# Widened row pitch for the fp32r activation planes (x, FFN hidden, late x), with matching changes to FFN indexing, the diff-attention V projection and SBUF padding

A Trainium2 kernel in Tile, reviewed for correctness before it was run.

## The reference

~~~python
import math
import jax, jax.numpy as jnp
from jax import lax
import numpy as np
D_MODEL = 1024
BATCH = 1
SEQ = 256
DEPTH = 2
CHUNK = 64
N_META = 16
Q_BLOCK = 128
N_MIXERS = 3
NEG_INF = -1e30
REL_BUCKETS = 32
REL_MAX_DIST = 128
REL_HEADS = 16
D_FF = 2816
A_HEADS = 8
A_HD = 64
A_VD = 2 * A_HD
B_HEADS = 16
B_Q_RANK = 256
B_KV_RANK = 256
B_VD = 64
IDX_HEADS = 8
IDX_DIM = 64
TOPK_MAX = 256
C_Q_HEADS = 16
C_KV_HEADS = 2
C_GROUP = C_Q_HEADS // C_KV_HEADS
C_HD = 64
WINDOW = 128
WINDOW_CHUNKS = -(-WINDOW // CHUNK)
C_BEHIND = WINDOW_CHUNKS * CHUNK
kernel_name = "chunked_hybrid_diff_dsa_swa_macaron"
def _rms_norm(x, g=None, eps=1e-6):
    xf = x.astype(jnp.float32)
    y = xf * lax.rsqrt(jnp.mean(xf * xf, axis=-1, keepdims=True) + eps)
    if g is not None:
        y = y * g.astype(jnp.float32)
    return y.astype(x.dtype)
def _swiglu(x, wi, wo):
    a, b = jnp.split(x @ wi, 2, axis=-1)
    return (jax.nn.silu(a) * b) @ wo
def _chunk_id(p):
    return jnp.where(p < N_META, 0, 1 + (p - N_META) // CHUNK)
def _rel_bucket(rel):
    half = REL_BUCKETS // 2
    max_exact = half // 2
    n = jnp.abs(rel)
    large = max_exact + (jnp.log(jnp.maximum(n, 1).astype(jnp.float32) / max_exact)
                         / math.log(REL_MAX_DIST / max_exact) * (half - max_exact)).astype(jnp.int32)
    large = jnp.minimum(large, half - 1)
    return jnp.where(rel > 0, half, 0) + jnp.where(n < max_exact, n, large)
def _rel_bias(rel_bias, rel):
    return rel_bias[_rel_bucket(rel)]
def _to_blocks(a):
    b, s = a.shape[:2]
    return jnp.moveaxis(a.reshape(b, s // Q_BLOCK, Q_BLOCK, *a.shape[2:]), 1, 0)
def _from_blocks(a):
    nb, b = a.shape[:2]
    return jnp.moveaxis(a, 0, 1).reshape(b, nb * Q_BLOCK, *a.shape[3:])
def _diff_attention(h, pos, cid, w_in, qk_norm, lam, subln, lambda_init, rel_bias):
    bsz, t, _ = h.shape
    q, k, v = jnp.split(h @ w_in, [2 * A_HEADS * A_HD, 4 * A_HEADS * A_HD], axis=-1)
    q = _rms_norm(q.reshape(bsz, t, A_HEADS, 2, A_HD), qk_norm[0])
    k = _rms_norm(k.reshape(bsz, t, A_HEADS, 2, A_HD), qk_norm[1])
    v = v.reshape(bsz, t, A_HEADS, A_VD)
    lf = lam.astype(jnp.float32)
    lam_full = jnp.exp(jnp.dot(lf[0], lf[1])) - jnp.exp(jnp.dot(lf[2], lf[3])) + lambda_init
    scale = A_HD ** -0.5
    def block(qb, qpos):
        nq = qpos.shape[0]
        bias = _rel_bias(rel_bias, pos[None, :] - qpos[:, None])
        bias = bias.reshape(nq, t, 2, A_HEADS).transpose(2, 3, 0, 1)
        logits = jnp.einsum("bqhmd,bkhmd->bmhqk", qb, k).astype(jnp.float32) * scale + bias
        visible = cid[None, :] <= _chunk_id(qpos)[:, None]
        p = jax.nn.softmax(jnp.where(visible, logits, NEG_INF), axis=-1)
        pd = p[:, 0] - lam_full * p[:, 1]
        return jnp.einsum("bhqk,bkhe->bqhe", pd.astype(v.dtype), v)
    o_meta = block(q[:, :N_META], pos[:N_META])
    o_real = _from_blocks(lax.map(lambda a: block(*a),
                                  (_to_blocks(q[:, N_META:]), pos[N_META:].reshape(-1, Q_BLOCK))))
    o = jnp.concatenate([o_meta, o_real], axis=1)
    o = _rms_norm(o, subln) * (1.0 - lambda_init)
    return o.reshape(bsz, t, A_HEADS * A_VD)
def _dsa_attention(h, pos, cid, w_in, latent_norm, w_uq, q_norm, w_uv, rel_bias, k_sel):
    bsz, t, _ = h.shape
    c_q, c_kv, k_idx, w_idx = jnp.split(
        h @ w_in, [B_Q_RANK, B_Q_RANK + B_KV_RANK, B_Q_RANK + B_KV_RANK + IDX_DIM], axis=-1)
    c_q = _rms_norm(c_q, latent_norm[0])
    c_kv = _rms_norm(c_kv, latent_norm[1])
    q_abs, q_idx = jnp.split(c_q @ w_uq, [B_HEADS * B_KV_RANK], axis=-1)
    q_abs = _rms_norm(q_abs.reshape(bsz, t, B_HEADS, B_KV_RANK), q_norm)
    q_idx = q_idx.reshape(bsz, t, IDX_HEADS, IDX_DIM)
    k_idx = _rms_norm(k_idx)
    w_idx = w_idx * IDX_HEADS ** -0.5
    gather = jax.vmap(lambda src, idx: src[idx])
    def block(qa, qi, wi, qpos):
        cid_q = _chunk_id(qpos)
        act = jax.nn.relu(jnp.einsum("bqhd,bsd->bqhs", qi, k_idx) * IDX_DIM ** -0.5)
        score = jnp.einsum("bqh,bqhs->bqs", wi, act).astype(jnp.float32)
        score = jnp.where(cid[None, :] <= cid_q[:, None], score, NEG_INF)
        _, sel = lax.top_k(score, k_sel)
        kv = gather(c_kv, sel)
        valid = cid[sel] <= cid_q[None, :, None]
        bias = _rel_bias(rel_bias, pos[sel] - qpos[None, :, None])
        logits = (jnp.einsum("bqhr,bqkr->bqhk", qa, kv).astype(jnp.float32) * B_KV_RANK ** -0.5
                  + jnp.swapaxes(bias, -1, -2))
        p = jax.nn.softmax(jnp.where(valid[:, :, None, :], logits, NEG_INF), axis=-1)
        o_lat = jnp.einsum("bqhk,bqkr->bqhr", p.astype(kv.dtype), kv)
        o = jnp.einsum("bqhr,hrd->bqhd", o_lat, w_uv)
        return o.reshape(o.shape[0], o.shape[1], B_HEADS * B_VD)
    o_meta = block(q_abs[:, :N_META], q_idx[:, :N_META], w_idx[:, :N_META], pos[:N_META])
    o_real = _from_blocks(lax.map(lambda a: block(*a),
                                  (_to_blocks(q_abs[:, N_META:]), _to_blocks(q_idx[:, N_META:]),
                                   _to_blocks(w_idx[:, N_META:]), pos[N_META:].reshape(-1, Q_BLOCK))))
    return jnp.concatenate([o_meta, o_real], axis=1)
def _swa_attention(h, w_in, qk_norm, sinks, rel_bias):
    bsz, t, _ = h.shape
    q, k, v = jnp.split(h @ w_in, [C_Q_HEADS * C_HD, (C_Q_HEADS + C_KV_HEADS) * C_HD], axis=-1)
    q = _rms_norm(q.reshape(bsz, t, C_Q_HEADS, C_HD), qk_norm[0])
    k = _rms_norm(k.reshape(bsz, t, C_KV_HEADS, C_HD), qk_norm[1])
    v = v.reshape(bsz, t, C_KV_HEADS, C_HD)
    sink = sinks.astype(jnp.float32).reshape(C_KV_HEADS, C_GROUP, 1, 1)
    def attend(qb, kb, vb, qpos, kpos, visible):
        nq, nk = qb.shape[1], kb.shape[1]
        bias = _rel_bias(rel_bias, kpos[None, :] - qpos[:, None])
        bias = bias.transpose(2, 0, 1).reshape(C_KV_HEADS, C_GROUP, nq, nk)
        qg = qb.reshape(bsz, nq, C_KV_HEADS, C_GROUP, C_HD)
        logits = jnp.einsum("bqgjd,bkgd->bgjqk", qg, kb).astype(jnp.float32) * C_HD ** -0.5 + bias
        logits = jnp.where(visible, logits, NEG_INF)
        logits = jnp.concatenate([logits, jnp.broadcast_to(sink, logits.shape[:-1] + (1,))], axis=-1)
        p = jax.nn.softmax(logits, axis=-1)[..., :-1]
        o = jnp.einsum("bgjqk,bkgd->bqgjd", p.astype(vb.dtype), vb)
        return o.reshape(bsz, nq, C_Q_HEADS * C_HD)
    meta_pos = jnp.arange(N_META)
    o_meta = attend(q[:, :N_META], k[:, :N_META], v[:, :N_META], meta_pos, meta_pos,
                    jnp.ones((N_META, N_META), dtype=bool))
    pad = ((0, 0), (C_BEHIND, 0), (0, 0), (0, 0))
    k_pad = jnp.pad(k[:, N_META:], pad)
    v_pad = jnp.pad(v[:, N_META:], pad)
    band = Q_BLOCK + C_BEHIND
    def real_block(qb, blk):
        start = blk * Q_BLOCK
        fq = start + jnp.arange(Q_BLOCK)
        fk = start - C_BEHIND + jnp.arange(band)
        kb = jnp.concatenate([k[:, :N_META], lax.dynamic_slice_in_dim(k_pad, start, band, axis=1)], axis=1)
        vb = jnp.concatenate([v[:, :N_META], lax.dynamic_slice_in_dim(v_pad, start, band, axis=1)], axis=1)
        cq, ck = fq // CHUNK, fk // CHUNK
        in_window = ((fk[None, :] >= 0) & (ck[None, :] <= cq[:, None])
                     & (ck[None, :] >= cq[:, None] - WINDOW_CHUNKS))
        visible = jnp.concatenate([jnp.ones((Q_BLOCK, N_META), dtype=bool), in_window], axis=1)
        kpos = jnp.concatenate([meta_pos, N_META + fk])
        return attend(qb, kb, vb, N_META + fq, kpos, visible)
    nblk = (t - N_META) // Q_BLOCK
    o_real = _from_blocks(lax.map(lambda a: real_block(*a), (_to_blocks(q[:, N_META:]), jnp.arange(nblk))))
    return jnp.concatenate([o_meta, o_real], axis=1)
def setup_inputs(seed: int = 0) -> dict:
    key = jax.random.key(seed)
    ks = iter(jax.random.split(key, 32))
    f32 = jnp.float32
    n_a = len(range(0, DEPTH, N_MIXERS))
    n_b = len(range(1, DEPTH, N_MIXERS))
    n_c = len(range(2, DEPTH, N_MIXERS))
    def w(shape, fan_in):
        return jax.random.normal(next(ks), shape, f32) * fan_in ** -0.5
    def gain(shape):
        return 1.0 + 0.05 * jax.random.normal(next(ks), shape, f32)
    def rnd(shape, s):
        return s * jax.random.normal(next(ks), shape, f32)
    return {
        "x": jax.random.normal(next(ks), (BATCH, SEQ, D_MODEL), f32),
        "meta_tokens": rnd((N_META, D_MODEL), 1.0),
        "rel_bias": rnd((REL_BUCKETS, REL_HEADS), 0.5),
        "ln_ffn1": gain((DEPTH, D_MODEL)),
        "ffn1_wi": w((DEPTH, D_MODEL, 2 * D_FF), D_MODEL),
        "ffn1_wo": w((DEPTH, D_FF, D_MODEL), D_FF),
        "ln_mix": gain((DEPTH, D_MODEL)),
        "w_out": w((DEPTH, D_MODEL, D_MODEL), D_MODEL),
        "ln_ffn2": gain((DEPTH, D_MODEL)),
        "ffn2_wi": w((DEPTH, D_MODEL, 2 * D_FF), D_MODEL),
        "ffn2_wo": w((DEPTH, D_FF, D_MODEL), D_FF),
        "a_w_in": w((n_a, D_MODEL, 4 * A_HEADS * A_HD + A_HEADS * A_VD), D_MODEL),
        "a_qk_norm": gain((n_a, 2, A_HD)),
        "a_lambda": rnd((n_a, 4, A_HD), 0.1),
        "a_subln": gain((n_a, A_VD)),
        "b_w_in": w((n_b, D_MODEL, B_Q_RANK + B_KV_RANK + IDX_DIM + IDX_HEADS), D_MODEL),
        "b_latent_norm": gain((n_b, 2, B_KV_RANK)),
        "b_w_uq": w((n_b, B_Q_RANK, B_HEADS * B_KV_RANK + IDX_HEADS * IDX_DIM), B_Q_RANK),
        "b_q_norm": gain((n_b, B_KV_RANK)),
        "b_w_uv": w((n_b, B_HEADS, B_KV_RANK, B_VD), B_KV_RANK),
        "c_w_in": w((n_c, D_MODEL, (C_Q_HEADS + 2 * C_KV_HEADS) * C_HD), D_MODEL),
        "c_qk_norm": gain((n_c, 2, C_HD)),
        "c_sinks": rnd((n_c, C_Q_HEADS), 0.5),
    }
def reference(x, meta_tokens, rel_bias, ln_ffn1, ffn1_wi, ffn1_wo, ln_mix, w_out, ln_ffn2, ffn2_wi,
              ffn2_wo, a_w_in, a_qk_norm, a_lambda, a_subln, b_w_in, b_latent_norm, b_w_uq, b_q_norm,
              b_w_uv, c_w_in, c_qk_norm, c_sinks):
    bsz, s, d = x.shape
    k_sel = min(TOPK_MAX, s // 4)
    t = N_META + s
    pos = jnp.arange(t)
    cid = _chunk_id(pos)
    h = jnp.concatenate([jnp.broadcast_to(meta_tokens.astype(x.dtype), (bsz, N_META, d)), x], axis=1)
    for layer in range(DEPTH):
        h = h + 0.5 * _swiglu(_rms_norm(h, ln_ffn1[layer]), ffn1_wi[layer], ffn1_wo[layer])
        hn = _rms_norm(h, ln_mix[layer])
        kind, j = layer % N_MIXERS, layer // N_MIXERS
        if kind == 0:
            lambda_init = 0.8 - 0.6 * math.exp(-0.3 * layer)
            mix = _diff_attention(hn, pos, cid, a_w_in[j], a_qk_norm[j], a_lambda[j], a_subln[j],
                                  lambda_init, rel_bias)
        elif kind == 1:
            mix = _dsa_attention(hn, pos, cid, b_w_in[j], b_latent_norm[j], b_w_uq[j], b_q_norm[j],
                                 b_w_uv[j], rel_bias, k_sel)
        else:
            mix = _swa_attention(hn, c_w_in[j], c_qk_norm[j], c_sinks[j], rel_bias)
        h = h + mix @ w_out[layer]
        h = h + 0.5 * _swiglu(_rms_norm(h, ln_ffn2[layer]), ffn2_wi[layer], ffn2_wo[layer])
    return h[:, N_META:]
_drawn_inputs = setup_inputs
def setup_inputs(seed=0):
    import zlib
    import numpy as np
    out = dict(_drawn_inputs(seed))
    spreads = {}
    factors = {'a_lambda': 2.92, 'b_q_norm': 8.0}
    for name, (base, spread) in spreads.items():
        noise = np.random.default_rng([zlib.crc32(name.encode()), seed]).standard_normal(out[name].shape)
        drawn = base * np.exp(spread * noise) if base else spread * noise
        out[name] = __import__('jax').numpy.asarray(drawn.astype(out[name].dtype))
    for name, factor in factors.items():
        out[name] = (out[name] * factor).astype(out[name].dtype)
    return out
~~~

## The kernel before

This version passed the check below.

Parts that the change does not touch are left out, as marked.

~~~python
from contextlib import ExitStack
import numpy as np
import concourse.bass as bass
import concourse.bacc as bacc
import concourse.tile as tile
from concourse import act_sets
from concourse import mybir
from concourse.bass_utils import run_bass_kernel_spmd
F32 = mybir.dt.float32
F32R = mybir.dt.float32r
BF = mybir.dt.bfloat16
AF = mybir.ActivationFunctionType
OP = mybir.AluOpType
AX = mybir.AxisListType
PSUM = bass.MemoryType.PSUM
DRAM = bass.MemoryType.DRAM
D = 1024
KT = D // 128
SEQ = 256
NM = 16
T = NM + SEQ
DFF = 2816
FT = DFF // 128
EPS = 1e-6
NEG = -1e30
GONE = -3e38
LAMBDA_INIT = 0.2
AH = 8
BH = 16
IH = 8
NREL = 399
CH = 2048
WARM = 8
RAW = 3
PIECES = {1: 4, 2: 2}
LN_EXP = act_sets.set_names().index("natural_log_exp_and_others")
def weight_plan():
    plan = []
    for l in range(2):
        plan += [("w_ffn1_wi", l * FT + j, 2048) for j in range(FT)]
        plan += [("w_ffn1_wo", l * 16 + j, 1408) for j in range(16)]
        if l == 0:
            for h in range(AH):
                plan += [("w_qk", h, 2048), ("w_v", h, 1024)]
        else:
            plan += [("w_bq", 0, 2048), ("w_bi", 0, 1024), ("w_bkv", 0, 2048), ("w_uqi", 0, 1024)]
            plan += [("w_uqa", j, 2048) for j in range(4)] + [("w_uv", 0, 2048)]
        plan += [("w_out", l * 4 + j, 2048) for j in range(4)]
        plan += [("w_ffn2_wi", l * FT + j, 2048) for j in range(FT)]
        plan += [("w_ffn2_wo", l * 16 + j, 1408) for j in range(16)]
    return plan
def trunk(ctx, tc, d, out):
    nc = tc.nc
    PE, ACT, DVE, POOL = nc.tensor, nc.scalar, nc.vector, nc.gpsimd
    const = ctx.enter_context(tc.tile_pool(name="const", bufs=1))
    wraw = ctx.enter_context(tc.tile_pool(name="wraw", bufs=RAW))
    whi = ctx.enter_context(tc.tile_pool(name="whi", bufs=4))
    wlo = ctx.enter_context(tc.tile_pool(name="wlo", bufs=3))
    small = ctx.enter_context(tc.tile_pool(name="small", bufs=2))
    dram = ctx.enter_context(tc.tile_pool(name="dram", bufs=1, space=DRAM))
    ps = ctx.enter_context(tc.tile_pool(name="ps", bufs=1, space=PSUM))
    def psa():
        return ps.tile([128, 512], F32, name="pa", bufs=3)
    def psb():
        return ps.tile([128, 512], F32, name="pb", bufs=3)
    def psc():
        return ps.tile([128, 512], F32, name="pc", bufs=2)
    plan = weight_plan()
    class Stream:
        def __init__(self):
            self.raw, self.h, self.l, self.nd, self.nhi, self.nlo, self.at = {}, {}, {}, 0, 0, 0, -1
        def dma(self, upto):
            while self.nd < min(upto, len(plan)):
                i = self.nd
                name, idx, n = plan[i]
                r = wraw.tile([128, CH], F32, name="wr")
# ... lines 77 to 84 left out
        def hi(self, n=4):
            while self.nhi < min(self.at + 1 + n, len(plan)):
                i = self.nhi
                name, _, m = plan[i]
                w = whi.tile([128, CH], F32R, name="wh")
                p = self.pieces(i)
                for s in range(p):
                    c = slice(s * m // p, (s + 1) * m // p)
                    if name == "w_v":
                        DVE.tensor_copy(w[:, c], self.raw[i][:, c])
                    else:
                        ACT.copy(w[:, c], self.raw[i][:, c])
                self.h[i] = w
                self.nhi += 1
        def lo(self, n=3):
            while self.nlo < min(self.at + 1 + n, len(plan)):
# ... lines 101 to 104 left out
                w = wlo.tile([128, CH], F32R, name="wl")
                r = self.raw.pop(i)
                if plan[i][0] == "w_uv":
                    self.uv = r
                p = self.pieces(i)
                for s in range(p):
                    c = slice(s * m // p, (s + 1) * m // p)
                    DVE.tensor_tensor(w[:, c], r[:, c], self.h[i].bitcast(F32)[:, c], OP.subtract)
                self.l[i] = w
                self.nlo += 1
                self.dma(self.nlo + RAW)
        def next(self):
            self.at += 1
            return self.h.pop(self.at), self.l.pop(self.at)
        def ahead(self):
            self.lo()
# ... lines 121 to 123 left out
    def after(a, b):
        tc.add_manual_dep(a.ins, b.ins.name,
# ... lines 126 to 134 left out
    with tc.tile_pool(name="warm", bufs=1) as wp:
        warm = wp.tile([128, 512], BF, name="warm")
# ... lines 137 to 140 left out
    h = const.tile([128, KT, T], F32, name="h")
    gn = const.tile([128, 80], F32, name="gn")
    r0 = wraw.tile([128, CH], F32, name="wr")
# ... lines 144 to 150 left out
    cst = const.tile([128, 256], F32, name="cst")
# ... lines 152 to 154 left out
    oncep = once.enter_context(tc.tile_pool(name="once", bufs=1))
    lamt = oncep.tile([128, 256], F32, name="lamt")
    nc.gpsimd.dma_start(lamt, bass.AP(tensor=d["lam"].tensor, offset=d["lam"].offset,
                                      ap=[[0, 128], [1, 256]]))
    rbt = oncep.tile([32, 16], F32, name="rbt")
    nc.gpsimd.dma_start(rbt, d["rel_bias"])
    oht = oncep.tile([32, 400], F32, name="oht")
    nc.gpsimd.dma_start(oht, d["onehot"])
    ones_d = const.tile([128, 128], F32, name="ones_d")
    POOL.memset(ones_d, 1.0 / D)
    epst = const.tile([128, 1], F32, name="epst")
    POOL.memset(epst, EPS)
    epsq = const.tile([128, 1], F32, name="epsq")
    POOL.memset(epsq, 256 * EPS)
    def ln(i):
        return lambda k: gn[:, 8 * i + k:8 * i + k + 1]
    X = dict(h=const.tile([128, KT, T], F32R, name="xh"), l=const.tile([128, KT, T], F32R, name="xl"))
    acc = const.tile([128, T], F32, name="acc")
    R = const.tile([128, T], F32, name="R")
    def split(hi, lo, src):
        ACT.copy(hi, src)
        DVE.tensor_tensor(lo, src, hi.bitcast(F32), OP.subtract)
    def prep_x(k, g, c0=0):
        c = slice(c0, T)
        xh, xl = X["h"], X["l"]
        ACT.activation(xh[:, k, c], h[:, k, c], AF.Copy, scale=g(k))
        DVE.scalar_tensor_tensor(xl[:, k, c], h[:, k, c], g(k), xh.bitcast(F32)[:, k, c],
                                 op0=OP.mult, op1=OP.subtract)
    def prep_s(k, c0=0):
        c = slice(c0, T)
        if k == 0:
            ACT.activation(acc[:, c], h[:, k, c], AF.Square)
        else:
            sq = small.tile([128, T], F32, name="sq")
            ACT.activation(sq[:, c], h[:, k, c], AF.Square)
            DVE.tensor_tensor(acc[:, c], acc[:, c], sq[:, c], OP.add)
    def rsqrt(dst, src, t=None, load=None, eps=epst):
        p = src.shape[0]
        i = ACT.activation(dst, src, AF.Ln, bias=eps[0:p])
        if load is not None:
            after(i, load)
        ACT.activation(dst, dst, AF.Exp, scale=-0.5)
        if t is not None:
            DVE.tensor_tensor(t, dst, dst, OP.mult)
            DVE.scalar_tensor_tensor(t, src, EPS, t, op0=OP.add, op1=OP.mult)
            DVE.tensor_scalar(t, t, -0.5, 1.5, op0=OP.mult, op1=OP.add)
            DVE.tensor_tensor(dst, dst, t, OP.mult)
    def rstd(psum_tile, c0=0):
        c = slice(c0, T)
        PE.matmul(psum_tile[:, c], ones_d, acc[:, c], start=True, stop=True)
        load = log_exp_tables()
        t = small.tile([128, T], F32, name="sq")
        rsqrt(R[:, c], psum_tile[:, c], t[:, c], load)
    def mm3(ps, wh, wl, bh, bl, start, stop):
        PE.matmul(ps, wh, bh, start=start, stop=False)
        PE.matmul(ps, wh, bl, start=False, stop=False)
        PE.matmul(ps, wl, bh, start=False, stop=stop)
    wh0 = whi.tile([128, CH], F32R, name="wh")
    wl0 = wlo.tile([128, CH], F32R, name="wl")
    for k in range(KT):
        c = slice(256 * k, 256 * k + 256)
        prep_x(k, ln(0))
        ACT.copy(wh0[:, c], r0[:, c])
        DVE.tensor_tensor(wl0[:, c], r0[:, c], wh0.bitcast(F32)[:, c], OP.subtract)
    ws.h[0], ws.l[0] = wh0, wl0
    ws.nhi = ws.nlo = 1
# ... lines 221 to 223 left out
    ws.hi(3)
    for k in range(KT):
        prep_s(k)
    W = const.tile([128, 16, T], F32, name="W")
    def build_bias(ps):
        PE.matmul(ps[0:16, 0:400], rbt, oht, start=True, stop=True)
        f = oncep.tile([16, 400], F32, name="frel")
        ACT.copy(f, ps[0:16, 0:400])
        fd = dram.tile([16, 16, 400], F32, name="fd")
        nc.gpsimd.dma_start(fd, f[:, None, :].to_broadcast([16, 16, 400]))
        for a in range(8):
            src = bass.AP(tensor=fd.tensor, offset=fd.offset + 127 - 16 * a,
                          ap=[[399, 16], [6400, 16], [1, T]])
            nc.gpsimd.dma_start(W[16 * a:16 * a + 16], src)
        POOL.memset(W[0:64, :, 208:T], NEG)
    def evac_h(mt, ps, half, g, c0):
        c = slice(c0, T)
        if half:
            DVE.scalar_tensor_tensor(h[:, mt, c], ps[:, c], 0.5, h[:, mt, c], op0=OP.mult, op1=OP.add)
        else:
            DVE.tensor_tensor(h[:, mt, c], ps[:, c], h[:, mt, c], OP.add)
        if g is None:
            nc.sync.dma_start(out[:, mt, :], h[:, mt, c])
        else:
            prep_x(mt, g, c0)
            prep_s(mt, c0)
    def ffn(g_next, c0=0, extra=None, first=0):
        c = slice(c0, T)
        with tc.tile_pool(name="act", bufs=1) as actp, tc.tile_pool(name="ev", bufs=2) as ev:
            ah = actp.tile([128, FT, T], F32R, name="ah")
            al = actp.tile([128, FT, T], F32R, name="al")
            ub = {}
            def act_lo(j):
                DVE.tensor_tensor(al[:, j, c], ub.pop(j)[:, c], ah.bitcast(F32)[:, j, c], OP.subtract)
            def evac(j, pa, pb):
                t = ev.tile([128, T], F32, name="t")
                s = ev.tile([128, T], F32, name="s")
                b = ev.tile([128, T], F32, name="b")
                DVE.tensor_tensor(t[:, c], pa[:, c], R[:, c], OP.mult)
                last_silu.append(ACT.activation(s[:, c], t[:, c], AF.Silu))
                DVE.tensor_tensor(b[:, c], pb[:, c], R[:, c], OP.mult)
                ws.ahead()
                if j:
                    act_lo(j - 1)
                DVE.tensor_tensor(b[:, c], s[:, c], b[:, c], OP.mult)
                ACT.copy(ah[:, j, c], b[:, c])
                ub[j] = b
            pairs = {}
            for j in range(FT):
                wh, wl = ws.next()
                pa, pb = psa(), psb()
                for k in range(KT):
                    for m, ps in ((0, pa), (1, pb)):
                        s = slice((2 * k + m) * 128, (2 * k + m + 1) * 128)
                        mm3(ps[:, c], wh[:, s], wl[:, s], X["h"][:, k, c], X["l"][:, k, c],
                            k == 0, k == KT - 1)
                pairs[j] = pa, pb
                if j == first:
                    rstd(psc(), c0)
                    if extra:
                        extra(psc())
                if j >= first:
                    for i in sorted(pairs):
                        evac(i, *pairs.pop(i))
            act_lo(FT - 1)
            for mt in range(KT):
                ps = psc()
                for half in range(2):
                    wh, wl = ws.next()
                    for kk in range(11):
                        f = half * 11 + kk
                        s = slice(kk * 128, kk * 128 + 128)
                        mm3(ps[:, c], wh[:, s], wl[:, s], ah[:, f, c], al[:, f, c], f == 0, f == FT - 1)
                    if half == 0:
                        ws.ahead()
                evac_h(mt, ps, True, g_next, c0)
                ws.ahead()
    def diff_attention():
        with tc.tile_pool(name="da", bufs=2) as da, tc.tile_pool(name="dp", bufs=1) as dp:
            ones_v = dp.tile([128, 128], F32, name="ones_v")
            POOL.memset(ones_v, 1.0 / 128)
            blk_r = dp.tile([128, 128], F32R, name="blk_r")
            POOL.tensor_copy(blk_r, blk64)
            dots = dp.tile([128, 8], F32, name="dots")
            scr = dp.tile([128, 64], F32, name="scr")
            nlam = dp.tile([128, 1], F32, name="nlam")
            gk = dp.tile([128, 2], F32, name="gk")
            oh = dp.tile([128, AH, T], F32R, name="oh")
            ol = dp.tile([128, AH, T], F32R, name="ol")
            vpad, vts, mpad, pds = [], [], [], []
            for i in range(2):
                v = dp.tile([128, 384], F32, name=f"vpad{i}")
                POOL.memset(v[:, T:384], 0.0)
                vpad.append(v)
                m = dp.tile([128, 128], F32, name=f"mpad{i}")
                POOL.memset(m, 0.0)
                mpad.append(m)
                p = dp.tile([128, 2, 384], F32, name=f"pd{i}")
                POOL.memset(p[:, 0, 144:256], 0.0)
                POOL.memset(p[:, 1, 272:384], 0.0)
                pds.append(p)
            st = {}
            def setup():
                for i in range(2):
# ... lines 328 to 331 left out
                DVE.scalar_tensor_tensor(nlam, dots[:, 3:4], -LAMBDA_INIT, dots[:, 2:3],
                                         op0=OP.add, op1=OP.subtract)
                DVE.tensor_tensor(gk[:, 0:1], gn[:, 48:49], gn[:, 49:50], OP.mult)
                DVE.tensor_scalar(gk[:, 0:1], gk[:, 0:1], 0.125, None, op0=OP.mult)
                DVE.tensor_scalar(gk[:, 1:2], gn[:, 50:51], 1.0 - LAMBDA_INIT, None, op0=OP.mult)
            ps1, pj = psb, psa
            def proj_qk(i):
                wh, wl = ws.next()
                ps = (psc(), psc()) if i == 1 else (pj(), pj())
                for m in range(2):
                    for k in range(KT):
                        s = slice((2 * k + m) * 128, (2 * k + m + 1) * 128)
                        mm3(ps[m][:, :T], wh[:, s], wl[:, s], X["h"][:, k, :], X["l"][:, k, :], k == 0, k == KT - 1)
                    if i == 0 and m == 0:
                        rstd(ps1())
                st[i] = dict(ps=ps)
            def square(src, sb, m, hs, ls, ts):
                hi = da.tile([128, T], F32R, name=f"sh{m}")
                lo = da.tile([128, T], F32R, name=f"sl{m}")
                t = da.tile([128, T], F32, name=f"st{m}")
                ACT.activation(hi, src, AF.Square)
                POOL.tensor_tensor(t, sb, sb, OP.mult)
                POOL.tensor_tensor(lo, t, hi.bitcast(F32), OP.subtract)
                hs.append(hi)
                ls.append(lo)
                ts.append(t)
            def evac_qk(i):
                ps = st[i].pop("ps")
                qk = da.tile([128, 2, T], F32, name="qk")
                st[i]["sq"] = [], [], []
                for m in range(2):
                    DVE.tensor_tensor(qk[:, m, :], ps[m][:, :T], R, OP.mult)
                    square(qk[:, m, :], qk[:, m, :], m, *st[i]["sq"])
                st[i]["qk"] = qk
            def proj_v(i):
                wh, wl = ws.next()
                ps = pj()
                for k in range(KT):
                    s = slice(k * 128, k * 128 + 128)
                    mm3(ps[:, :T], wh[:, s], wl[:, s], X["h"][:, k, :], X["l"][:, k, :], k == 0, k == KT - 1)
                DVE.tensor_tensor(vpad[i % 2][:, 0:T], ps[:, :T], R, OP.mult)
            def norm_mm(i):
                e = st[i]
                ps = pj(), pj()
                for m in range(2):
                    PE.matmul(ps[m][:, :T], blk_r, e["sq"][0][m], start=True, stop=False)
                    PE.matmul(ps[m][:, :T], blk_r, e["sq"][1][m], start=False, stop=True)
                e["nps"] = ps
            def norm_fin(i):
                e = st[i]
                ps = e.pop("nps")
                rr = e["sq"][2]
                qkn = da.tile([128, 2, T], F32, name="qkn")
# ... lines 385 to 390 left out
            def v_t(i):
                v = vpad[i % 2]
                ps = ps1()
                for kt in range(3):
                    PE.transpose(ps[:, 128 * kt:128 * kt + 128], v[:, 128 * kt:128 * kt + 128], ident)
                vt = da.tile([128, 384], F32, name="vt", bufs=3)
                ACT.copy(vt, ps[:, 0:384])
                st[i]["vt"] = vt
            def logits(i):
                e = st[i]
                qkn = e["qkn"]
                ps = [psc() for m in range(2)]
# ... lines 403 to 409 left out
                pt = da.tile([128, 2, 416], F32, name="p", bufs=2)
                sd = da.tile([128, 16], F32, name="sd", bufs=3)
                mt = da.tile([16, 2, NM], F32, name="mt", bufs=3)
                ms = da.tile([16, 8], F32, name="ms", bufs=3)
                e.update(p=pt, sd=sd, mt=mt, ms=ms)
                for m in range(2):
                    hb = m * AH + i
                    DVE.tensor_tensor_reduce(out=pt[:, m, 0:272], in0=ps[m][:, 0:272], in1=W[:, hb, :],
                                             scale=1.0, scalar=-3.0e38, op0=OP.add, op1=OP.max,
                                             accum_out=sd[:, m:m + 1])
                    DVE.tensor_tensor_reduce(out=pt[:, m, 272:416], in0=ps[m][:, 272:416],
                                             in1=W[:, hb, 128:272], scale=1.0, scalar=-3.0e38,
                                             op0=OP.add, op1=OP.max, accum_out=sd[:, 2 + m:3 + m])
                DVE.tensor_scalar(sd[:, 4:8], sd[:, 0:4], -1.0, None, op0=OP.mult)
                for m in range(2):
                    ACT.activation(pt[:, m, 0:272], pt[:, m, 0:272], AF.Exp, bias=sd[:, 4 + m:5 + m],
# ... lines 426 to 430 left out
                DVE.tensor_reduce(out=ms[:, 0:2], in_=mt, axis=AX.X, op=OP.max)
                DVE.tensor_tensor(mt, mt, ms[:, 0:2].unsqueeze(2).to_broadcast([16, 2, NM]), OP.subtract)
                ACT.activation(mt, mt, AF.Exp)
            def soft_fin(i):
                e = st[i]
                pt, sd, mt, ms = e["p"], e["sd"], e["mt"], e["ms"]
                DVE.reciprocal(sd[:, 12:16], sd[:, 8:12])
                DVE.tensor_scalar(sd[:, 8:10], sd[:, 13:16:2], nlam, None, op0=OP.mult)
                ACT.activation(pt[:, 1, 0:272], pt[:, 1, 0:272], AF.Copy, scale=sd[:, 8:9])
                ACT.activation(pt[:, 1, 272:416], pt[:, 1, 272:416], AF.Copy, scale=sd[:, 9:10])
                DVE.tensor_reduce(out=ms[:, 2:4], in_=mt, axis=AX.X, op=OP.add)
                DVE.reciprocal(ms[:, 4:6], ms[:, 2:4])
                DVE.tensor_scalar(ms[:, 6:7], ms[:, 5:6], nlam[0:16], None, op0=OP.mult)
                DVE.tensor_scalar(mt[:, 0, :], mt[:, 0, :], ms[:, 4:5], None, op0=OP.mult)
                DVE.scalar_tensor_tensor(mpad[i % 2][0:16, 0:16], mt[:, 1, :], ms[:, 6:7], mt[:, 0, :],
                                         op0=OP.mult, op1=OP.add)
# ... lines 447 to 451 left out
            def p_t(i):
# ... lines 453 to 460 left out
                pta = da.tile([128, 528], F32, name="pta")
                ACT.copy(pta[:, NM:528], pa)
                ACT.copy(pta[:, 0:NM], pb[:, 0:NM])
                st[i]["pta"] = pta
            def av(i):
                e = st[i]
                ps = ps1()
                vt, pta = e["vt"], e["pta"]
# ... lines 469 to 471 left out
                o = da.tile([128, T], F32, name="o")
                so = da.tile([128, T], F32, name="so")
                ACT.activation(so, ps[:, :T], AF.Square)
                ACT.copy(o, ps[:, :T])
                e["o"], e["so"] = o, so
            def subln_mm(i):
                e = st[i]
                ps = ps1()
                PE.matmul(ps[:, :T], ones_v, e["so"], start=True, stop=True)
                e["sps"] = ps
            def subln_fin(i):
                e = st.pop(i)
                so, o = e["so"], e["o"]
                rsqrt(so, e["sps"][:, :T])
                DVE.scalar_tensor_tensor(o, o, gk[:, 1:2], so, op0=OP.mult, op1=OP.mult)
                split(oh[:, i, :], ol[:, i, :], o)
            def wout_part(ps, w, m, k0, k1):
                wh, wl = w
                for k in range(k0, k1):
                    s = slice((2 * k + m) * 128, (2 * k + m + 1) * 128)
                    mm3(ps[:, :T], wh[:, s], wl[:, s], oh[:, k, :], ol[:, k, :], k == 0, k == KT - 1)
            for i in range(AH):
                proj_qk(i)
# ... lines 495 to 526 left out
            w0 = ws.next()
            g = [pj(), pj(), None, None]
            soft_fin(n - 1)
            wout_part(g[0], w0, 0, 0, 5)
# ... lines 531 to 545 left out
            for mt in range(4):
                wout_part(g[mt], (w0, w1)[mt // 2], mt % 2, 7, 8)
                if mt == 1:
                    ws.lo(1)
                evac_h(mt, g[mt], False, ln(2), 0)
            ws.ahead()
            for grp in (2, 3):
                w = ws.next()
                for m in range(2):
                    ps = pj()
                    wout_part(ps, w, m, 0, 8)
                    evac_h(2 * grp + m, ps, False, ln(2), 0)
                ws.ahead()
    def dsa():
        q0 = NM
        Q = slice(q0, T)
        with tc.tile_pool(name="sa", bufs=2) as sa, tc.tile_pool(name="sp", bufs=1) as sp, \
                ExitStack() as late:
            early = ExitStack()
            se = early.enter_context(tc.tile_pool(name="se", bufs=1))
            ones_r = sp.tile([128, 128], F32, name="ones_r")
            POOL.memset(ones_r, 1.0 / 256)
            sel = sp.tile([128, 2, T], F32, name="sel")
# ... lines 569 to 571 left out
            hsel = sp.tile([128, 4, 32], F32, name="hsel")
# ... lines 573 to 579 left out
            def proj(ps, w, m, cs, nm):
                wh, wl = w
                for k in range(KT):
                    s = slice((nm * k + m) * 128, (nm * k + m + 1) * 128)
                    mm3(ps, wh[:, s], wl[:, s], X["h"][:, k, cs], X["l"][:, k, cs], k == 0, k == KT - 1)
            A = slice(0, T)
            w = ws.next()
            cq = se.tile([128, 2, SEQ], F32, name="cq")
            sq = se.tile([128, 2, T], F32, name="sqa")
# ... lines 589 to 600 left out
            ki = se.tile([128, T], F32, name="ki")
            sk = se.tile([64, T], F32, name="sk")
# ... lines 603 to 605 left out
            ckv = se.tile([128, 2, T], F32, name="ckv")
            sq2 = se.tile([128, 2, T], F32, name="sqb")
# ... lines 608 to 612 left out
            rq = se.tile([128, T], F32, name="rq")
            rsqrt(rq[:, :SEQ], pn[:, :SEQ])
            cqh = sp.tile([128, 2, SEQ], F32R, name="cqh")
            cql = sp.tile([128, 2, SEQ], F32R, name="cql")
# ... lines 617 to 623 left out
            kin = se.tile([128, T], F32, name="kin")
            rk1 = se.tile([64, T], F32, name="rk1")
            rsqrt(rk1, pn2[0:64, :T], sk)
            DVE.tensor_tensor(kin[0:64], ki[0:64], rk1, OP.mult)
            ACT.copy(kin[64:128], kin[0:64])
            proj(pk[1][:, :T], w, 1, A, 2)
            for m in range(2):
# ... lines 631 to 634 left out
            qi = se.tile([128, 4, SEQ], F32, name="qi")
            for m in range(4):
                ps = ps1()
                for k in range(2):
                    s = slice((2 * m + k) * 128, (2 * m + k + 1) * 128)
                    mm3(ps[:, :SEQ], w[0][:, s], w[1][:, s], cqh[:, k, :], cql[:, k, :], k == 0, k == 1)
                ACT.activation(qi[:, m, :], ps[:, :SEQ], AF.Copy, scale=0.125)
            ws.ahead()
            wt = se.tile([128, 2, 8], F32, name="wt")
            pt = ps1()
            for b in range(2):
                PE.transpose(pt[:, 8 * b:8 * b + 8], ki[64:72, 16 + 128 * b:144 + 128 * b], ident[64:72, 64:72])
            ACT.activation(wt, pt[:, 0:16].rearrange("p (b e) -> p b e", b=2), AF.Copy, scale=float(IH ** -0.5))
            pn = ps1()
            for m in range(2):
                PE.matmul(pn[:, :T], ones_r, sq2[:, m, :], start=m == 0, stop=m == 1)
            rk = se.tile([128, T], F32, name="rk")
            rsqrt(rk, pn[:, :T])
            ckh = sp.tile([128, 2, T], F32R, name="ckh")
            ckl = sp.tile([128, 2, T], F32R, name="ckl")
            ckg = sp.tile([128, 2, T], F32, name="ckg")
# ... lines 656 to 661 left out
            V = sp.tile([128, 2, 1024], F32, name="V")
            VB = sp.tile([80, 512], F32, name="VB")
            vparts = [(kt, c, half) for kt, c in ((0, 0), (1, 144)) for half in range(2)]
            def v_part16():
# ... lines 666 to 671 left out
                for half in range(2):
                    ACT.copy(VB[64 * half:64 * half + 16, :], ps[64 * half:64 * half + 16, :])
            def v_part(kt, c, half, w):
                ps = ps1()
# ... lines 676 to 681 left out
                e = slice(512 * half, 512 * half + 512)
                ACT.copy(V[:, kt, e], ps)
            qa0 = const.tile([128, KT, T], F32, name="xh").rearrange("p k t -> p (k t)")
            qas = {hh: qa0[:, 512 * hh:512 * hh + 512] for hh in range(4)}
            psum_s = psa()
            sqs = {}
            def q_abs(hh, w):
                ps = psb()
                for m in range(2):
                    for k in range(2):
                        s = slice((4 * (hh % 4) + 2 * m + k) * 128, (4 * (hh % 4) + 2 * m + k + 1) * 128)
                        mm3(ps[:, m * SEQ:(m + 1) * SEQ], w[0][:, s], w[1][:, s], cqh[:, k, :], cql[:, k, :],
                            k == 0, k == 1)
                s1 = sa.tile([128, 2 * SEQ], F32, name="s1")
                ACT.activation(s1, ps, AF.Square)
                s2 = sa.tile([128, SEQ], F32, name="s2", bufs=5)
                (POOL if hh < 12 else DVE).tensor_tensor(s2, s1[:, :SEQ], s1[:, SEQ:], OP.add)
                sqs[hh] = s2
                if hh < 8:
                    ACT.copy(qas[hh], ps)
                else:
                    DVE.tensor_copy(qas[hh], ps)
            def ssum(j):
                for g in range(4):
                    PE.matmul(psum_s[32 * g:32 * g + 32, :SEQ], hsel[:, j, :], sqs.pop(4 * j + g),
                              start=j == 0, stop=j == 3)
            def score(i):
                for b, kc in ((0, W0), (1, W1)):
# ... lines 710 to 714 left out
                    for e in range(2):
                        r = se.tile([128, T], F32, name="r", bufs=3)
# ... lines 717 to 724 left out
            for m in range(2):
                ACT.activation(ckg[:, m, :], ckv[:, m, :], AF.Copy, scale=gn[:, 56 + m:57 + m])
            ck16 = sp.tile([128, 2, NM], F32, name="ck16")
            POOL.tensor_copy(ck16, ckv[:, :, 128:144])
            early.close()
            sv = late.enter_context(tc.tile_pool(name="sv", bufs=2))
            m8 = sp.tile([128, 2, 8], F32, name="m8")
# ... lines 732 to 737 left out
            qa = sv.tile([128, BH - 4, 2 * SEQ], F32, name="qa", bufs=1)
# ... lines 739 to 754 left out
            ss = sp.tile([128, SEQ], F32, name="ss")
            ACT.copy(ss, psum_s[:, :SEQ])
            pt = psb()
            for b in range(2):
                PE.transpose(pt[:, 128 * b:128 * b + 128], ss[:, 128 * b:128 * b + 128], ident)
            rh = sp.tile([128, 2, 4, 4], F32, name="rh")
            rsqrt(rh, pt[:, 0:256].rearrange("p (b g j) -> p b g j", b=2, g=4)[:, :, :, 0:4], eps=epsq)
            o_h = const.tile([128, KT, T], F32R, name="xh")[:, :, :SEQ]
            o_l = const.tile([128, KT, T], F32R, name="xl")[:, :, :SEQ]
            st = {}
            cbs = {}
            B1, B0 = slice(0, 272), slice(272, 416)
            def comb(i):
                cb = sa.tile([128, 416], F32, name="cb", bufs=3)
# ... lines 769 to 771 left out
            def logits(i):
                cb = cbs.pop(i)
                ps = psc()
                for k in range(2):
# ... lines 776 to 780 left out
                p = sa.tile([128, 416], F32, name="p", bufs=4)
                sd = sa.tile([128, 8], F32, name="sd", bufs=4)
                for b, c in ((1, B1), (0, B0)):
                    DVE.scalar_tensor_tensor(p[:, c], ps[:, c], rh[:, b, i % 4, i // 4:i // 4 + 1], cb[:, c],
                                             op0=OP.mult, op1=OP.add)
                    DVE.tensor_reduce(out=sd[:, b:b + 1], in_=p[:, c], axis=AX.X, op=OP.max)
                DVE.tensor_scalar(sd[:, 2:4], sd[:, 0:2], -1.0, None, op0=OP.mult)
                for b, c in ((1, B1), (0, B0)):
                    ACT.activation(p[:, c], p[:, c], AF.Exp, bias=sd[:, 2 + b:3 + b], accum_out=sd[:, 4 + b:5 + b])
                st[i] = p, sd
            def soft_fin(i):
                p, sd = st[i]
                DVE.reciprocal(sd[:, 6:8], sd[:, 4:6])
                for b, c in ((1, B1), (0, B0)):
                    DVE.tensor_scalar(p[:, c], p[:, c], sd[:, 6 + b:7 + b], None, op0=OP.mult)
            def p_t(i):
                p, _ = st[i]
                pa, pb = ps1(), ps1()
                PE.transpose(pa[:, 0:128], p[:, 272:400], ident)
# ... lines 800 to 804 left out
                pta = sa.tile([128, 384], F32, name="pta")
                ptb = sa.tile([80, 256], F32, name="ptb")
                ACT.copy(pta, pa[:, 0:384])
                ACT.copy(ptb[o, :], pb[0:16, 0:256])
                st[i] = (pta, ptb)
            def av(i):
                pta, ptb = st.pop(i)
                if i % 2 == 0:
                    st["o"] = ps1()
                ps = st["o"][64 * (i % 2):64 * (i % 2) + 64]
                v = slice(64 * i, 64 * i + 64)
                PE.matmul(ps[:, 0:256], V[:, 0, v], pta[:, 0:256], start=True, stop=False)
# ... lines 817 to 820 left out
                if i % 2 == 1:
                    split(o_h[:, i // 2, :], o_l[:, i // 2, :], st["o"][:, 0:256])
            comb(0)
            comb(1)
# ... lines 825 to 831 left out
                    v_part(*vparts[2], w)
                    v_part(*vparts[3], w)
                if i == 1:
                    v_part16()
                if i == 3:
                    ws.ahead()
                if i >= 2:
                    p_t(i - 2)
                if i >= 1:
                    soft_fin(i - 1)
                if i >= 3:
                    av(i - 3)
            x2 = const.tile([128, 16, T], F32R, name="W")
            X["h"], X["l"] = x2[:, 0:KT, :], x2[:, KT:16, :]
            def wout_part(ps, w, m, k0, k1):
                wh, wl = w
                for k in range(k0, k1):
                    s = slice((2 * k + m) * 128, (2 * k + m + 1) * 128)
                    mm3(ps[:, Q], wh[:, s], wl[:, s], o_h[:, k, :], o_l[:, k, :], k == 0, k == KT - 1)
            soft_fin(n - 1)
            w0 = ws.next()
            g = [psc(), None, None, None]
            p_t(n - 2)
            wout_part(g[0], w0, 0, 0, 6)
            av(n - 3)
            p_t(n - 1)
# ... lines 858 to 867 left out
            for mt in range(4):
                wout_part(g[mt], (w0, w1)[mt // 2], mt % 2, 6, 8)
                if mt == 1:
                    ws.lo(1)
                evac_h(mt, g[mt], False, ln(5), q0)
            ws.ahead()
            for grp in (2, 3):
                w = ws.next()
                for m in range(2):
                    ps = psc()
                    wout_part(ps, w, m, 0, 8)
                    evac_h(2 * grp + m, ps, False, ln(5), q0)
                ws.ahead()
    ffn(ln(1), extra=build_bias, first=1)
    diff_attention()
    once.close()
    ffn(ln(3))
    ffn(ln(4))
    dsa()
    ffn(None, c0=NM)
def _layout(inp):
    f = np.float32
    a = {k: np.asarray(v) for k, v in inp.items()}
    d = {}
    def pairs(w):
        n = w.shape[1] // 256
        return w.reshape(KT, 128, n, 2, 128).transpose(2, 1, 0, 3, 4).reshape(n, 128, KT * 256)
    hT = np.concatenate([a["meta_tokens"], a["x"][0]], axis=0).T
    d["hT"] = hT.reshape(KT, 128, T).transpose(1, 0, 2)
    for s in ("ffn1", "ffn2"):
        wi = a[s + "_wi"].reshape(2, KT, 128, 2, FT, 128)
        d[f"w_{s}_wi"] = wi.transpose(0, 4, 2, 1, 3, 5).reshape(2 * FT, 128, 2048)
        wo = a[s + "_wo"].reshape(2, 2, 11, 128, KT, 128)
        d[f"w_{s}_wo"] = wo.transpose(0, 4, 1, 3, 2, 5).reshape(32, 128, 1408)
    aw = a["a_w_in"][0]
    qk = np.stack([aw[:, :1024].reshape(D, AH, 128), aw[:, 1024:2048].reshape(D, AH, 128)], axis=2)
    d["w_qk"] = pairs(qk.reshape(D, 2048))
    d["w_v"] = aw[:, 2048:].reshape(KT, 128, AH, 128).transpose(2, 1, 0, 3).reshape(AH, 128, 1024)
    d["w_out"] = np.concatenate([pairs(a["w_out"][0]), pairs(a["w_out"][1])], axis=0)
    bw = a["b_w_in"][0]
    d["w_bq"] = pairs(bw[:, 0:256])
    d["w_bkv"] = pairs(bw[:, 256:512])
    bi = np.zeros((D, 128), f)
    bi[:, :72] = bw[:, 512:584]
    d["w_bi"] = bi.reshape(KT, 128, 128).transpose(1, 0, 2).reshape(1, 128, 1024)
    uq = a["b_w_uq"][0]
    d["w_uqi"] = uq[:, 4096:].reshape(2, 128, 4, 128).transpose(1, 2, 0, 3).reshape(1, 128, 1024)
# ... lines 915 to 917 left out
    for i, (n, l) in enumerate((("ln_ffn1", 0), ("ln_mix", 0), ("ln_ffn2", 0),
                                ("ln_ffn1", 1), ("ln_mix", 1), ("ln_ffn2", 1))):
        g[:, 8 * i:8 * i + 8] = a[n][l].reshape(KT, 128).T
    g[:, 48] = np.tile(a["a_qk_norm"][0, 0], 2)
    g[:, 49] = np.tile(a["a_qk_norm"][0, 1], 2)
# ... lines 923 to 936 left out
    for j in range(NREL):
        rel = j - 271
        n = abs(rel)
        b = n if n < 8 else 7 + sum(n >= e for e in edges)
        oh[b + (16 if rel > 0 else 0), j] = 1.0
    d["onehot"] = oh
    return {k: np.ascontiguousarray(v) for k, v in d.items()}
def build(shapes):
    nc = bacc.Bacc("TRN2", target_bir_lowering=False, num_devices=1)
    d = {k: nc.dram_tensor(k, s, F32, kind="ExternalInput").ap() for k, s in shapes.items()}
    out = nc.dram_tensor("out_0_dram", (128, KT, SEQ), F32, kind="ExternalOutput").ap()
# ... lines 948 to 950 left out
def kernel(**inputs):
# ... lines 952 to 954 left out
    o = r.results[0]["out_0_dram"]
    return np.ascontiguousarray(o.transpose(2, 1, 0).reshape(1, SEQ, D))
~~~

## The change

The change gives the moving operands of the three-pass fp32r matmuls a regular placement in SBUF. The x planes get a row pitch of 320 elements, the FFN hidden planes 320 or 256, and small pad tiles move the first rows to 256-byte boundaries. For the last FFN the x planes are repacked into the slot of `W` with pitch 256, and the column offset is kept in `X["o"]`. The V projection of the diff attention now evacuates into a rotating work tile instead of a persistent one.

~~~diff
--- before.py
+++ after.py
@@ -28,8 +28,10 @@
 AH = 8
 BH = 16
 IH = 8
 NREL = 399
+XS = 320
+AS = (320, 320, 320, 256)
 CH = 2048
 WARM = 8
 RAW = 3
 PIECES = {1: 4, 2: 2}
@@ -167,19 +169,21 @@
     epsq = const.tile([128, 1], F32, name="epsq")
     POOL.memset(epsq, 256 * EPS)
     def ln(i):
         return lambda k: gn[:, 8 * i + k:8 * i + k + 1]
-    X = dict(h=const.tile([128, KT, T], F32R, name="xh"), l=const.tile([128, KT, T], F32R, name="xl"))
+    const.tile([128, 16], F32, name="pad0")
+    X = dict(h=const.tile([128, KT, XS], F32R, name="xh"), l=const.tile([128, KT, XS], F32R, name="xl"), o=0)
+    const.tile([128, 48], F32, name="pad1")
     acc = const.tile([128, T], F32, name="acc")
     R = const.tile([128, T], F32, name="R")
     def split(hi, lo, src):
         ACT.copy(hi, src)
         DVE.tensor_tensor(lo, src, hi.bitcast(F32), OP.subtract)
     def prep_x(k, g, c0=0):
         c = slice(c0, T)
-        xh, xl = X["h"], X["l"]
-        ACT.activation(xh[:, k, c], h[:, k, c], AF.Copy, scale=g(k))
-        DVE.scalar_tensor_tensor(xl[:, k, c], h[:, k, c], g(k), xh.bitcast(F32)[:, k, c],
+        xh, xl, xc = X["h"], X["l"], slice(c0 - X["o"], T - X["o"])
+        ACT.activation(xh[:, k, xc], h[:, k, c], AF.Copy, scale=g(k))
+        DVE.scalar_tensor_tensor(xl[:, k, xc], h[:, k, c], g(k), xh.bitcast(F32)[:, k, xc],
                                  op0=OP.mult, op1=OP.subtract)
     def prep_s(k, c0=0):
         c = slice(c0, T)
         if k == 0:
@@ -246,16 +250,19 @@
             nc.sync.dma_start(out[:, mt, :], h[:, mt, c])
         else:
             prep_x(mt, g, c0)
             prep_s(mt, c0)
-    def ffn(g_next, c0=0, extra=None, first=0):
+    def ffn(i, g_next, c0=0, extra=None, first=0):
         c = slice(c0, T)
+        ac = slice(0, T - c0)
+        xc = slice(c0 - X["o"], T - X["o"])
         with tc.tile_pool(name="act", bufs=1) as actp, tc.tile_pool(name="ev", bufs=2) as ev:
-            ah = actp.tile([128, FT, T], F32R, name="ah")
-            al = actp.tile([128, FT, T], F32R, name="al")
+            actp.tile([128, 32 if i == 0 else 16], F32, name="pad2")
+            ah = actp.tile([128, FT, AS[i]], F32R, name="ah")
+            al = actp.tile([128, FT, AS[i]], F32R, name="al")
             ub = {}
             def act_lo(j):
-                DVE.tensor_tensor(al[:, j, c], ub.pop(j)[:, c], ah.bitcast(F32)[:, j, c], OP.subtract)
+                DVE.tensor_tensor(al[:, j, ac], ub.pop(j)[:, c], ah.bitcast(F32)[:, j, ac], OP.subtract)
             def evac(j, pa, pb):
                 t = ev.tile([128, T], F32, name="t")
                 s = ev.tile([128, T], F32, name="s")
                 b = ev.tile([128, T], F32, name="b")
@@ -265,36 +272,36 @@
                 ws.ahead()
                 if j:
                     act_lo(j - 1)
                 DVE.tensor_tensor(b[:, c], s[:, c], b[:, c], OP.mult)
-                ACT.copy(ah[:, j, c], b[:, c])
+                ACT.copy(ah[:, j, ac], b[:, c])
                 ub[j] = b
             pairs = {}
             for j in range(FT):
                 wh, wl = ws.next()
                 pa, pb = psa(), psb()
                 for k in range(KT):
                     for m, ps in ((0, pa), (1, pb)):
                         s = slice((2 * k + m) * 128, (2 * k + m + 1) * 128)
-                        mm3(ps[:, c], wh[:, s], wl[:, s], X["h"][:, k, c], X["l"][:, k, c],
+                        mm3(ps[:, c], wh[:, s], wl[:, s], X["h"][:, k, xc], X["l"][:, k, xc],
                             k == 0, k == KT - 1)
                 pairs[j] = pa, pb
                 if j == first:
                     rstd(psc(), c0)
                     if extra:
                         extra(psc())
                 if j >= first:
-                    for i in sorted(pairs):
-                        evac(i, *pairs.pop(i))
+                    for n in sorted(pairs):
+                        evac(n, *pairs.pop(n))
             act_lo(FT - 1)
             for mt in range(KT):
                 ps = psc()
                 for half in range(2):
                     wh, wl = ws.next()
                     for kk in range(11):
                         f = half * 11 + kk
                         s = slice(kk * 128, kk * 128 + 128)
-                        mm3(ps[:, c], wh[:, s], wl[:, s], ah[:, f, c], al[:, f, c], f == 0, f == FT - 1)
+                        mm3(ps[:, c], wh[:, s], wl[:, s], ah[:, f, ac], al[:, f, ac], f == 0, f == FT - 1)
                     if half == 0:
                         ws.ahead()
                 evac_h(mt, ps, True, g_next, c0)
                 ws.ahead()
@@ -340,9 +347,9 @@
                 ps = (psc(), psc()) if i == 1 else (pj(), pj())
                 for m in range(2):
                     for k in range(KT):
                         s = slice((2 * k + m) * 128, (2 * k + m + 1) * 128)
-                        mm3(ps[m][:, :T], wh[:, s], wl[:, s], X["h"][:, k, :], X["l"][:, k, :], k == 0, k == KT - 1)
+                        mm3(ps[m][:, :T], wh[:, s], wl[:, s], X["h"][:, k, 0:T], X["l"][:, k, 0:T], k == 0, k == KT - 1)
                     if i == 0 and m == 0:
                         rstd(ps1())
                 st[i] = dict(ps=ps)
             def square(src, sb, m, hs, ls, ts):
@@ -367,10 +374,12 @@
                 wh, wl = ws.next()
                 ps = pj()
                 for k in range(KT):
                     s = slice(k * 128, k * 128 + 128)
-                    mm3(ps[:, :T], wh[:, s], wl[:, s], X["h"][:, k, :], X["l"][:, k, :], k == 0, k == KT - 1)
-                DVE.tensor_tensor(vpad[i % 2][:, 0:T], ps[:, :T], R, OP.mult)
+                    mm3(ps[:, :T], wh[:, s], wl[:, s], X["h"][:, k, 0:T], X["l"][:, k, 0:T], k == 0, k == KT - 1)
+                v = da.tile([128, T], F32, name="v")
+                DVE.tensor_tensor(v, ps[:, :T], R, OP.mult)
+                st[i]["v"] = v
             def norm_mm(i):
                 e = st[i]
                 ps = pj(), pj()
                 for m in range(2):
@@ -840,10 +849,13 @@
                 if i >= 1:
                     soft_fin(i - 1)
                 if i >= 3:
                     av(i - 3)
-            x2 = const.tile([128, 16, T], F32R, name="W")
-            X["h"], X["l"] = x2[:, 0:KT, :], x2[:, KT:16, :]
+            x2 = const.tile([128, 17, SEQ], F32R, name="W").rearrange("p k t -> p (k t)")
+            n2 = KT * SEQ
+            X["h"] = x2[:, 48:n2 + 48].rearrange("p (k t) -> p k t", t=SEQ)
+            X["l"] = x2[:, n2 + 48:2 * n2 + 48].rearrange("p (k t) -> p k t", t=SEQ)
+            X["o"] = NM
             def wout_part(ps, w, m, k0, k1):
                 wh, wl = w
                 for k in range(k0, k1):
                     s = slice((2 * k + m) * 128, (2 * k + m + 1) * 128)
@@ -877,15 +889,15 @@
                     ps = psc()
                     wout_part(ps, w, m, 0, 8)
                     evac_h(2 * grp + m, ps, False, ln(5), q0)
                 ws.ahead()
-    ffn(ln(1), extra=build_bias, first=1)
+    ffn(0, ln(1), extra=build_bias, first=1)
     diff_attention()
     once.close()
-    ffn(ln(3))
-    ffn(ln(4))
+    ffn(1, ln(3))
+    ffn(2, ln(4))
     dsa()
-    ffn(None, c0=NM)
+    ffn(3, None, c0=NM)
 def _layout(inp):
     f = np.float32
     a = {k: np.asarray(v) for k, v in inp.items()}
     d = {}
~~~

## The check

The check is the build for the chip, then a run in the instruction-level simulator with its race detector on. The run must end, and the outputs must be finite and agree with the reference within bounds. The ways it can end:

A. it passes
B. a data race: two accesses to the same memory (SBUF, PSUM or DRAM) that nothing orders, a PSUM bank conflict among them
C. a semaphore race: a wait that different increments can meet, or an increment or clear that is not ordered with a wait and can change what the wait sees
D. deadlock or hang: instructions wait on each other for ever, whether the build finds the cycle, the simulator stops, or the run times out
E. NaN or inf turns up in an output or on the way
F. wrong values: finite, but they differ from the reference by more than the check allows
G. a read of memory that was never written or still holds another tile's data, or an access out of bounds
H. the build refuses the kernel: no space, an operand or instruction that the hardware rules do not allow, or a check of the builder such as low-precision accumulation
I. the chip stops the program with an error

## The review, before the run

**V path of the diff attention (highest risk).**
- Before, `proj_v` ended with `DVE.tensor_tensor(vpad[i % 2][:, 0:T], ps[:, :T], R, OP.mult)`. That was the only visible write to columns 0..271 of `vpad`.
- The other write is `POOL.memset(v[:, T:384], 0.0)`, which covers columns 272..383 only.
- Now `proj_v` writes `v = da.tile([128, T], F32, name="v")` and stores it as `st[i]["v"] = v`.
- The diff does not touch `v_t`. It still starts with `v = vpad[i % 2]` and transposes `v[:, 128 * kt:128 * kt + 128]` for kt 0, 1 and 2.
- kt 0 and 1 read columns 0..255, and kt 2 reads 256..383. So 272 of the 384 columns have no writer, from the first head on.
- Nothing shown reads `st[i]["v"]`, and the omitted lines are unchanged, so they cannot know this new key.
- Tile cannot repair this. It orders accesses to the same tile, and no write exists to order against. The pad memset gives `vpad` its slot, so the build has no reason to stop.

**What those bytes hold.**
- The fixed pools come to const 50944, weights 81920, small 2176 and once 4288, together 139328 bytes per partition.
- The pads imply a base of about 64 bytes: `ah` then starts at 139520 = 545·256. The late x data also starts on a 256-byte boundary. Both support the count.
- FFN 0 adds 128 + 56320 + 6528 and ends near 202368.
- In the attention, `da` is 44448 bytes and `dp` follows. `vpad0` begins near 202624, just above everything FFN 0 wrote.
- The bytes are therefore probably virgin and filled with NaN. With another allocation order they would belong to an earlier tile.
- Either way the first fault is an unwritten read in `v_t`. If it were let through, NaN would pass through `vt`, `av` and `split` into `oh`/`ol`, and from there into h.

**Space.**
- `da` now has an extra 2·1088 bytes while both `vpad` tiles stay.
- Attention total: 139392 + 44448 + 29024 = 212864, against about 208 KiB (the usable figure on the Trainium skill's SBUF page). It fits only narrowly if no hidden tile exists, so a refusal for space is a real second risk.
- FFN 0 at 202368 and dsa at about 211200 fit.

**x planes.** `prep_x` writes `xc = slice(c0 - X["o"], T - X["o"])`. With o=0 this is 0..271 of 320, and with o=16, c0=16 it is 0..255. The FFN reads the same `xc`. `proj_qk` and `proj_v` read `0:T`, and dsa slices explicitly. The gap columns 272..319 are never read. Safe.

**Late x.** 17·256 = 4352 elements equals the old 16·272, so the tag `W` does not grow. The planes are 48..2095 and 2096..4143, disjoint and inside. `X["o"] = NM` is set before the `evac_h` calls that write them. Tile orders the reuse after the last reader of the bias, as before.

**Reused xh/xl tags.** `qa0` and `o_h`/`o_l` keep shape `[128, KT, T]` in the larger slots. `qa0` needs 2048 of 2176 elements. Safe.

**FFN hidden planes.** `ac = slice(0, T - c0)` is used by the ACT copy, `act_lo` and the second matmul alike. `AS[3] = 256` matches T − 16. The inner loop variable is renamed to `n`. Safe.

**Pads.** `pad0`, `pad1` and `pad2` are never accessed, so they only take space.

**PSUM, semaphores, slots.** Bank tags, matmul start/stop flags and weight order are unchanged, and Tile generates all semaphores. The new `v` tag has two slots with no reader, so it cannot block.

**Numerics.** The hi/lo splits compute the same values, and only addresses move.

**Least trusted:** `proj_v` against `v_t`. One side of the hand-over moved to a new tile and the other did not.

Chances: A 2, B 1, C 0, D 1, E 29, F 3, G 51, H 13, I 0.

Forecast: G.

## The result

The version produced NaN or inf.

~~~text
NonfiniteError: pb_2622 has 34816 nan elements, 70.83333333333334%
~~~

## The repair

A later version passed the same check. Against the failing version:

~~~diff
--- before.py
+++ after.py
@@ -370,21 +370,19 @@
                     DVE.tensor_tensor(qk[:, m, :], ps[m][:, :T], R, OP.mult)
                     square(qk[:, m, :], qk[:, m, :], m, *st[i]["sq"])
                 st[i]["qk"] = qk
             def proj_v(i):
                 wh, wl = ws.next()
                 ps = pj()
                 for k in range(KT):
                     s = slice(k * 128, k * 128 + 128)
                     mm3(ps[:, :T], wh[:, s], wl[:, s], X["h"][:, k, 0:T], X["l"][:, k, 0:T], k == 0, k == KT - 1)
-                v = da.tile([128, T], F32, name="v")
-                DVE.tensor_tensor(v, ps[:, :T], R, OP.mult)
-                st[i]["v"] = v
+                DVE.tensor_tensor(vpad[i % 2][:, 0:T], ps[:, :T], R, OP.mult)
             def norm_mm(i):
                 e = st[i]
                 ps = pj(), pj()
                 for m in range(2):
                     PE.matmul(ps[m][:, :T], blk_r, e["sq"][0][m], start=True, stop=False)
                     PE.matmul(ps[m][:, :T], blk_r, e["sq"][1][m], start=False, stop=True)
                 e["nps"] = ps
             def norm_fin(i):
                 e = st[i]
~~~

## Why

**The fault.** In the failing version `proj_v` ends with `v = da.tile([128, T], F32, name="v")`, `DVE.tensor_tensor(v, ps[:, :T], R, OP.mult)` and `st[i]["v"] = v`. The projected V of each head therefore goes to a new tile in the pool `da`.

Its consumer, `v_t`, did not change. It takes `v = vpad[i % 2]` and runs `PE.transpose(ps[:, 128 * kt:128 * kt + 128], v[:, 128 * kt:128 * kt + 128], ident)` for kt 0, 1 and 2. No printed line reads `st[i]["v"]`.

The one remaining printed write to `vpad` is `POOL.memset(v[:, T:384], 0.0)`, which fills columns 272 to 383. Columns 0 to 271 have lost their writer. The memset still gives the tile its slot, so the build went through. No dependency is missing between two existing instructions; the write itself is missing.

**The arithmetic of the message.** `ps1` is `psb`, whose tiles are named `pb`, the name in the message.
- kt 0 transposes columns 0 to 127, all unwritten: 128·128 = 16384 NaN elements.
- kt 1 transposes columns 128 to 255, all unwritten: another 16384.
- kt 2 transposes columns 256 to 383. Columns 256 to 271 are unwritten and land on output partitions 0 to 15 across 128 columns, which gives 2048. The other 112 columns are the memset zeros.

The sum is 34816, exactly the count reported. Divided by 70.8333 % it gives 49152 = 128·384, so the checked access is 384 columns wide, not the 512 of the whole tile. The printed instruction of that width on this tile is `ACT.copy(vt, ps[:, 0:384])`, directly after the transposes. One transpose covers only 128 columns.

**Why NaN and not a refused read.** The count means that every unwritten element held NaN. The bytes had never been written, rather than belonging to an earlier tile, and the transposes' read of them was not refused. The NaN values passed through the transposes, and the non-finite check stopped the run at the PSUM tile.

**The repair.** `DVE.tensor_tensor(vpad[i % 2][:, 0:T], ps[:, :T], R, OP.mult)` replaces the three lines. It puts V back into the tile that `v_t` reads, and Tile again has a write and a read on one tile to order. This is a cure: the data reaches its consumer, and the later version passed the whole check, values included.

Dropping the `da` tile `v` also frees its slots, which has no part in this failure, since the build had already succeeded.

The rest of the change stays in the passing version: `XS`, `AS`, the pad tiles, `xc` and `ac`, the repacked late x, and `X["o"]`. None of it caused the failure.

**Not settled.** The message does not say which head or which of the two `vpad` tiles was read. The width points to the ACT copy, but no instruction is named. The SBUF addresses that the review estimated are not printed, although the NaN count agrees with memory that was never written.

## On a chip

Yes: the projected V would never reach `v_t`, so layer 0 attention would work on whatever bytes `vpad` happened to hold and the result would be wrong, by the code alone. What those bytes would be on a chip, and whether they are finite, nothing shown tells; a run on a chip was not run.

## The review in hindsight

The review found the cause, with the same lines and the same 272 columns, but chose G instead of E, giving G 51 and E 29.

The step that went wrong is the use made of "Either way the first fault is an unwritten read in `v_t`." The sentence is true of the code, but as the ground for G it merged two cases that the review itself had just separated: virgin bytes "filled with NaN", and bytes of an earlier tile. It had judged the first case the probable one. For these transposes nothing refused the read; the NaN travelled on and was reported as a non-finite value. The review's own placement estimate, with `vpad0` "just above everything FFN 0 wrote", therefore pointed to E.

The sentence on what follows, through `vt`, `av` and `split` into `oh`/`ol`, was not put to the test. The run stopped at the `pb` tile that the transposes write.

The possible space refusal at 13 did not occur. The passes over the pitch, the late x and the hidden planes hold, since the later version keeps those parts and passed.

## What to carry to other kernels

When a change moves a producer's output to a new tile, look up every reader of the old tile and every reader of the new one; a new tile or dictionary key that nobody reads is a sign that half of the hand-over was left behind. A partial memset can hide this, because the old tile still gets a slot and the build succeeds. To predict the symptom, ask what the unwritten bytes hold and which instruction reads them: never-written memory, read here by a PE transpose, showed up as NaN one instruction stage later, and the count of bad elements, 128·272, matched the size of the missing region exactly.
